# A change to a kernel

A Trainium2 kernel in raw Bass. Each change is traced through the code before it is run; then its result is given, and at the end why.

## The inputs

From the reference program:

~~~python
D_MODEL = 1024
BATCH = 1
SEQ = 1024
DEPTH = 2
CTX_LEN = 256
GRID_W = 64
HEAD_DIM = 64
ROPE_BASE = 10000.0
EPS = 1e-6
NEG_INF = -1e30
ATTN_SCALE = HEAD_DIM ** -0.5
Q_BLOCK = 128
N_EVEN = (DEPTH + 1) // 2
N_ODD = DEPTH // 2
A_HEADS = 8
A_KV_HEADS = 2
A_GROUP = A_HEADS // A_KV_HEADS
WINDOW = 128
A_WIDTH = A_HEADS * HEAD_DIM
B_HEADS = 4
B_VDIM = 2 * HEAD_DIM
B_WIDTH = B_HEADS * B_VDIM
EVEN_SPLITS = (A_WIDTH, A_KV_HEADS * HEAD_DIM, A_KV_HEADS * HEAD_DIM, A_WIDTH,
               B_HEADS * 2 * HEAD_DIM, B_HEADS * 2 * HEAD_DIM, B_WIDTH, B_WIDTH)
EVEN_IN = sum(EVEN_SPLITS)
G_HEADS = 4
G_DK = (D_MODEL // 2) // G_HEADS
G_DV = D_MODEL // G_HEADS
G_RANK = 16
G_TAU = 16.0
G_CHUNK = 64
ODD_SPLITS = (G_HEADS * G_DK, G_HEADS * G_DK, G_HEADS * G_DV, G_HEADS * G_DV, G_RANK, G_RANK)
ODD_IN = sum(ODD_SPLITS)
DEPTH_2 = 1
CHUNK = 64
N_META = 16
POOL_GROUPS = 4
POOL_WINDOWS = (2, 4, 8, 16)
POOL_WIDTH = D_MODEL // 4
CONV_WIDTH = D_MODEL // 4
def setup_inputs(seed=0):
    out = dict(first_inputs(seed))
    for name, value in second_inputs(seed + 1).items():
        if name != "x":
            out[name + "_2"] = value
    return out
def setup_inputs(seed=0):
    import zlib
    import numpy as np
    out = dict(_drawn_inputs(seed))
    spreads = {}
    factors = {'a_q_norm': 8.0,
     'a_k_norm': 8.0,
     'a_sink': 8.0,
     'b_q_norm': 4.919,
     'b_k_norm': 5.105,
     'b_lambda_q1': 44.842,
     'b_lambda_k1': 4.551,
     'b_lambda_q2': 3.817,
     'b_lambda_k2': 2.972,
     'b_subln': 3.238,
     'gla_ba_f': 3.615,
     'gla_ba_b': 3.732,
     'norm1_g_2': 3.06,
     'pool_b_2': 23.271,
     'conv_b_2': 17.583,
     'conv_ln_g_2': 17.068,
     'conv_ln_b_2': 29.606,
     'router_g_b_2': 17.62,
     'router_e_b_2': 41.978,
     'final_g_2': 8.013,
     'norm2_g_2': 6.32}
    for name, (base, spread) in spreads.items():
        noise = np.random.default_rng([zlib.crc32(name.encode()), seed]).standard_normal(out[name].shape)
        drawn = base * np.exp(spread * noise) if base else spread * noise
        out[name] = jnp.asarray(drawn.astype(out[name].dtype))
    for name, factor in factors.items():
        out[name] = (out[name] * factor).astype(out[name].dtype)
    return out
~~~

## The kernel

This version passes the check below. Parts that the changes do not touch are left out, as marked.

~~~python
from contextlib import ExitStack
import itertools
import numpy as np
import concourse.bass as bass
from concourse import mybir
F32 = mybir.dt.float32
F32R = mybir.dt.float32r
BF16 = mybir.dt.bfloat16
ALU = mybir.AluOpType
ACT = mybir.ActivationFunctionType
AX = mybir.AxisListType.X
P = 128
D = 1024
KD = D // P
T = 1024
# ... lines 16 to 27 left out
GC = 64
GH, GDK, GDV = 4, 128, 256
# ... lines 30 to 52 left out
def shape_constants():
# ... lines 54 to 68 left out
    rows, cols = tok // 64, tok % 64
    ang = np.zeros((P, T), np.float32)
    for d in range(P):
        pos = rows if d % HD < 32 else cols
# ... lines 73 to 104 left out
ROUTE_WIDTHS = [("before", P), ("tile_end", 7), ("tile_at", 16), ("spare_off", 16), ("tile_no", 15), ("bound", NTILE + 1), ("column", P),
                ("token_hi", 2 * NTT), ("token_lo", 1), ("order", 4)]
# ... lines 107 to 127 left out
        self.eng, self.sem, self.n = eng, sem, 0
# ... lines 129 to 132 left out
def phase(nc, ctx):
    mine = []
    def sb(name, shape, dt=F32):
        return ctx.enter_context(nc.sbuf_tensor(f"{name}_{nc_tag(nc)}", shape, dt))
    def ps(name, shape, dt=F32):
        return ctx.enter_context(nc.psum_tensor(f"{name}_{nc_tag(nc)}", shape, dt))
    def sem(name):
        if not name.startswith("gp_"):
            mine.append(ctx.enter_context(nc.semaphore(f"{name}_{nc_tag(nc)}")))
            return mine[-1]
        return nc.alloc_semaphore(f"{name}_{nc_tag(nc)}")
# ... lines 144 to 167 left out
def setup_phase(nc, E, dram):
    with ExitStack() as ctx:
        sb, ps, sem = phase(nc, ctx)
# ... lines 171 to 176 left out
        sq = sb("squares", [P, 2, META + NT1])
# ... lines 178 to 186 left out
        def _(eng):
            eng.dma_start(E.par[:], dram["params"]).then_inc(par_in, 16)
            for i in range(0, KD, 2):
                eng.dma_start(tiles[:, i, :], dram["adaln_w0"][i][:, 0:2 * D]).then_inc(w_in[i], 16)
            eng.dma_start(E.con[:], dram["consts"]).then_inc(con_in, 16)
            for i in range(0, KD, 2):
                eng.dma_start(E.X[:, i, X0:X0 + NT1], dram["x0"][:, i, :]).then_inc(x_in[i], 16)
            eng.dma_start(E.mask32[:], dram["masks"]).then_inc(mask_in, 16)
        @block.scalar
        def _(eng):
            for i in range(1, KD, 2):
                eng.dma_start(tiles[:, i, :], dram["adaln_w0"][i][:, 0:2 * D]).then_inc(w_in[i], 16)
            eng.wait_ge(par_in, 16)
            eng.activation(sg[:], col(E.par, PARAM_AT, "cond"), ACT.Exp, scale=-1.0).then_inc(asteps, 1)
            eng.dma_start(E.X[:, :, 0:META], dram["meta"]).then_inc(meta_in, 16)
            for i in range(1, KD, 2):
                eng.dma_start(E.X[:, i, X0:X0 + NT1], dram["x0"][:, i, :]).then_inc(x_in[i], 16)
# ... lines 204 to 273 left out
class Weights:
    def __init__(self, nc, ctx, dram, ring=3, loaded=0):
        tag = nc_tag(nc)
        self.dram, self.ring, self.loaded = dram, ring, loaded
# ... lines 278 to 287 left out
class GlaFront:
    def __init__(self, nc, ctx, E):
        tag = nc_tag(nc)
        def sb(name, shape, dt=F32):
            return ctx.enter_context(nc.sbuf_tensor(f"{name}_{tag}", shape, dt))
        self.rank, self.wa = sb("rank", [RANK_ROWS, NT1], F32R), sb("wa", [RANK_ROWS, GH * GDK], F32R)
# ... lines 294 to 297 left out
        self.M2, self.A2, self.CUM2 = (at(2 * NT1 * i, 2 * NT1).rearrange("p (d n) -> p d n", d=2) for i in range(3))
# ... lines 299 to 301 left out
    def decay_sums(self, eng, g):
        M, CUM = self.M2[:, g % 2, :], self.CUM2[:, g % 2, :]
# ... lines 304 to 309 left out
    def decay_to_end(self, eng, g):
        M, CUM = self.M2[:, g % 2, :], self.CUM2[:, g % 2, :]
# ... lines 312 to 314 left out
    def exps(self, eng, chain, g):
        M, A, CUM = self.M2[:, g % 2, :], self.A2[:, g % 2, :], self.CUM2[:, g % 2, :]
        eng.activation(self.dec[:, g % 4, :], self.bl[:, g % 4, :], ACT.Exp, scale=GLA_SCALE)
        eng.activation(A[:, 0:T], CUM[:, 0:T], ACT.Exp, scale=GLA_SCALE)
        chain(eng.activation(M, M, ACT.Exp, scale=GLA_SCALE))
# ... lines 320 to 324 left out
def gemm_phase(nc, E, wts, jobs, feed, adaln=None, decay_rows=None, spill=None, restore=None, sums=False, branch=None, front=None):
    with ExitStack() as ctx:
        sb, ps, sem = phase(nc, ctx)
# ... lines 328 to 332 left out
        wdram, NSTG, stage, whi, wlo = wts.dram, wts.ring, wts.stage, wts.hi, wts.lo
        NA = 4 if "gate" in kinds else 2
# ... lines 335 to 347 left out
        if feed.norm is not None:
            rstd = feed.norm.sums_of
            ss_done, mean_ready, rstd_ready = sem("square_sums_done"), sem("square_mean_ready"), sem("norm_rstd_ready")
# ... lines 351 to 353 left out
        if sums:
            sq = sb("squares", [P, 3, 512])
# ... lines 356 to 375 left out
        if "rope" in kinds:
# ... lines 377 to 384 left out
            tab_in, xg_ready, aux_done, rope_done, ms_ready, rs_ready = (
# ... lines 386 to 388 left out
        if "gate" in kinds:
# ... lines 390 to 393 left out
            gate_in = [sem(f"gp_gate_loaded{i}") for i in range(4)]
# ... lines 395 to 428 left out
        if front is not None:
# ... lines 430 to 436 left out
            raw = [fr.A2[0:RANK_ROWS, 0, :], fr.CUM2[0:RANK_ROWS, 0, 0:GH * GDK]]
            raw_hi = [fr.A2[0:RANK_ROWS, 1, :], fr.CUM2[0:RANK_ROWS, 1, 0:GH * GDK]]
# ... lines 439 to 447 left out
        for i, j in enumerate(jobs):
            if j.kind == "gate":
# ... lines 450 to 492 left out
        def _(eng):
# ... lines 494 to 513 left out
            if adaln is not None:
# ... lines 515 to 517 left out
                for f in range(4 * KD):
                    if f >= 2:
                        eng.wait_ge(ring_used, 2 * (f - 1))
                    eng.dma_start(ring[:, f % 2, :], adaln["gate"][f] if f < KD else adaln["w"][f - KD]).then_inc(ring_in[f % 2], 16)
            if "gate" in kinds:
                for i, j in enumerate(jobs):
                    if j.kind == "gate":
                        for t, (off, w) in enumerate(j.tiles):
                            if i >= 2:
                                eng.wait_ge(free[(i - 2) % NA], free_before[i - 2] + t + 1)
                            eng.dma_start(gts[i % 2][t], halves(j.a.gates[:, off:off + w])).then_inc(gate_in[2 * (i % 2) + t], 16)
        @block.scalar
        def _(eng):
# ... lines 531 to 549 left out
            def roots(i):
                for t, (off, n) in enumerate(jobs[i].tiles):
# ... lines 552 to 555 left out
                    eng.activation(rs[:, 0:n], aux[0][:, 0:n], ACT.Ln, scale=1.0 / HD, bias=E.eps[:]).then_inc(ms_ready, 1)
                    eng.wait_ge(ms_ready, r + 1)
# ... lines 558 to 565 left out
            def mean_root(t):
                off, n = feed.tiles[t]
                eng.wait_ge(ss_done, t + 1)
# ... lines 569 to 584 left out
            def squares(i):
                for t, (off, n) in enumerate(jobs[i].tiles):
                    x = E.X[:, jobs[i].a.f, X0 + off:X0 + off + n]
                    eng.wait_ge(free[i % NA], free_before[i] + t + 1)
                    if i == 0:
                        eng.activation(E.sums[:, X0 + off:X0 + off + n], x, ACT.Square).then_inc(sq_ready, 1)
                    else:
                        if i >= 2:
                            eng.wait_ge(summed, tiles_before[i - 2] + t + 1)
                        eng.activation(sq[:, t, 0:n], x, ACT.Square).then_inc(sq_ready, 1)
# ... lines 595 to 619 left out
            for i, j in enumerate(jobs):
                if sums and i >= 1:
                    squares(i - 1)
# ... lines 623 to 630 left out
                if j.kind != "gate":
                    next_w(i)
                a = acc[i % NA]
                for t, (off, n) in enumerate(j.tiles):
# ... lines 635 to 666 left out
                    elif j.kind == "gate" and j.a.last:
                        eng.wait_ge(gated, 4 * j.a.f + 2 + t + 1)
                        eng.activation(halves(j.a.hi[:, j.a.f, off:off + n]), merged(t, n), ACT.Copy).then_inc(m_hi, 1)
                if j.kind == "gate":
# ... lines 671 to 698 left out
            if sums:
                squares(NJ - 1)
# ... lines 701 to 707 left out
        def _(eng):
# ... lines 709 to 900 left out
            def log_sigmoid_part(p):
                d, off, n = z_pieces[p]
                eng.wait_ge(ln_done, p + 1)
                eng.scalar_tensor_tensor(fr.M2[:, d, off:off + n], z_part[p % 2][:, 0:n], 0.0, fr.A2[:, d, off:off + n],
# ... lines 905 to 921 left out
            for i, j in enumerate(jobs):
                if last_job[j.w] == i and j.w + 2 < NW and j.kind != "gate":
# ... lines 924 to 929 left out
                for t, (off, n) in enumerate(j.tiles):
# ... lines 931 to 959 left out
                    elif j.kind == "gate":
                        q = order[i, t]
                        eng.wait_ge(mm, done(i, t))
                        eng.wait_ge(gate_in[2 * (i % 2) + t], 16 * (i // 2 + 1))
                        m, gate, x = merged(t, n), gts[i % 2][t], halves(src)
                        if j.a.first:
                            if q >= 6:
                                eng.wait_ge(m_lo, q // 6 * 2 - 2 + t + 1)
                            eng.tensor_tensor(m, x, gate, ALU.mult).then_inc(free[i % NA], 1)
                            eng.wait_ge(free[i % NA], free_before[i] + t + 1)
                        else:
# ... lines 971 to 973 left out
                            eng.tensor_tensor(halves(gtmp[:, 0:n]), x, gate, ALU.mult).then_inc(free[i % NA], 1)
                            eng.wait_ge(free[i % NA], free_before[i] + t + 1)
                            eng.tensor_tensor(m, m, halves(gtmp[:, 0:n]), ALU.add).then_inc(gated, 1)
                if j.kind == "gate" and j.a.last:
# ... lines 978 to 982 left out
                if last_job[j.w] == i and j.w + 2 < NW and j.kind == "gate":
# ... lines 984 to 1009 left out
        def _(eng):
# ... lines 1011 to 1045 left out
            if feed.norm is not None:
                for t, (off, n) in enumerate(feed.tiles):
                    eng.matmul(acc[1][:, t, 0:n], col(E.con, CONST_AT, "ones"), feed.norm.sums_of(off, n),
                               start=True, stop=True).then_inc(ss_done, 1)
# ... lines 1050 to 1113 left out
class Chunk:
    def __init__(self, q, k, v, gate, out, units, sinks=None, frow=None, vcols=None):
        self.q, self.k, self.v, self.gate, self.out, self.units = q, k, v, gate, out, units
        self.sinks, self.frow, self.vcols = sinks, frow, vcols
class ChunkInputs:
    def __init__(self, nc, ctx, NT, NK):
        tag = nc_tag(nc)
        self.qs, self.kh, self.kl = (ctx.enter_context(nc.sbuf_tensor(f"{n}_{tag}", [P, 2, m, NT], F32R))
                                     for n, m in (("q_stack", 2), ("k_hi", NK), ("k_lo", NK)))
        self.vraw = ctx.enter_context(nc.sbuf_tensor(f"v_raw_{tag}", [P, NT], F32))
        self.gate = ctx.enter_context(nc.sbuf_tensor(f"gate_{tag}", [P, 2, NT], F32))
        self.qk_in, self.gate_in = ([nc.alloc_semaphore(f"{n}_loaded{i}_{tag}") for i in range(2)] for n in ("qk", "gate"))
        self.v_in = nc.alloc_semaphore(f"v_loaded_{tag}")
# ... lines 1127 to 1137 left out
    def load_gate(self, ch, c):
        return self.gate[:, c % 2, :], ch.gate, self.gate_in[c % 2]
def attention_phase(nc, E, NT, chunks, mode, inputs, restore=()):
    diff, fox, sink = mode == "diff", mode == "fox", mode == "sink"
    with ExitStack() as ctx:
        sb, ps, sem = phase(nc, ctx)
# ... lines 1144 to 1146 left out
        qs, kh, kl, vraw, gate = inputs.qs, inputs.kh, inputs.kl, inputs.vraw, inputs.gate
        qk_in, v_in, gate_in = inputs.qk_in, inputs.v_in, inputs.gate_in
# ... lines 1149 to 1154 left out
        on = sb("o_n", [P, 4, 2, P])
# ... lines 1156 to 1170 left out
        ss_ready, ms_ready, root_ready = sem("o_square_ready"), sem("o_mean_ready"), sem("o_root_ready")
# ... lines 1172 to 1239 left out
        def _(eng):
            def gated(m):
# ... lines 1242 to 1244 left out
                if m == outs_before[c]:
                    eng.wait_ge(gate_in[c % 2], 16 * (c // 2 + 1))
                n = P * u.rows
                o = oT[:, c % 2, u.q0:u.q0 + n]
                eng.tensor_tensor(o, o, gate[:, c % 2, u.q0:u.q0 + n], ALU.mult).then_inc(out_ready, 1)
# ... lines 1250 to 1290 left out
        def _(eng):
# ... lines 1292 to 1309 left out
            def root(i):
# ... lines 1311 to 1323 left out
                eng.activation(r, r, ACT.Ln, scale=1.0 / P, bias=E.eps[:]).then_inc(ms_ready, 1)
                eng.wait_ge(ms_ready, i + 1)
# ... lines 1326 to 1563 left out
class Wide:
    def __init__(self, chunk, pair, side, qh, ql, blocks, pieces, out, gate=None, frow=None, sinks=None):
        self.chunk, self.pair, self.side, self.qh, self.ql = chunk, pair, side, qh, ql
        self.blocks, self.pieces, self.out, self.gate, self.frow, self.sinks = blocks, pieces, out, gate, frow, sinks
def wide_attention_phase(nc, E, NT, units, keys, values, sink, consts, into=None, ahead=(), early={}):
    with ExitStack() as ctx:
        sb, ps, sem = phase(nc, ctx)
# ... lines 1571 to 1574 left out
        VS, CS, R, QS = min(NV, 2), min(NCK, 3), 4 if sink else 2, 4
# ... lines 1576 to 1587 left out
        if sink:
            gate, sel_raw, sel = sb("gate", [64, 3, 512]), sb("select_raw", [P, P]), sb("select", [P, P], F32R)
            nsc, es = sb("neg_sink_raw", [P, 8]), sb("sink_exp", [P, 2, 4])
        SP = [ps(f"scores{i}", [P, 512]) for i in range(3)]
        ST = [ps(f"scores_t{i}", [P, 512]) for i in range(2)]
# ... lines 1593 to 1601 left out
        gate_in = [sem(f"gate_loaded{i}") for i in range(3)]
# ... lines 1603 to 1648 left out
        def _(eng):
# ... lines 1650 to 1679 left out
            def load_gate(n):
                if n >= 3:
                    eng.wait_ge(out_ready, n - 2)
                for i in range(NP):
                    eng.dma_start(part(gate[:, n % 3, :], i), units[n].gate[i]).then_inc(gate_in[n % 3], 16)
# ... lines 1685 to 1774 left out
        def _(eng):
# ... lines 1776 to 1803 left out
            def output(n):
# ... lines 1805 to 1818 left out
                eng.wait_ge(gate_in[s], 16 * NP * (n // 3 + 1))
                eng.tensor_tensor(o, o, gate[:, s, :], ALU.mult).then_inc(out_ready, 1)
# ... lines 1821 to 1881 left out
        def _(eng):
# ... lines 1883 to 1893 left out
            def pre(n, i):
# ... lines 1895 to 1904 left out
                s, c, cols = SP[p % 3], u.chunk % CS, slice(P * h, P * h + P)
                qx, kx = (qs, kh) if sink else (q2, kl)
                ins = eng.matmul(s[:, 0:k1 - k0], qx[:, n % QS, cols], kx[:, c, k0:k1], start=True, stop=True)
# ... lines 1908 to 1929 left out
                                   start=False, stop=False, skip_group_check=True)
                    else:
                        eng.matmul(s[:, c0:c0 + mw], E.mask[:, 0:P], E.mask[:, m0:m0 + mw], start=False, stop=False,
                                   skip_group_check=True)
                eng.matmul(s[:, c0:512], kl[:, c, tok:tok + P], q2[:, n % QS, c0:512], start=False, stop=True).then_inc(st_done, 1)
            def add_sinks(n):
                if n >= 2:
                    eng.wait_ge(o_read, n - 1)
                eng.matmul(O[n % 2][:], sel[:], q2[:, n % QS, :], start=True, stop=False, skip_group_check=True)
            def pv(n, b):
                u, q = units[n], blocks_before[n] + b
                tok, w, c0, _, _ = u.blocks[b]
                eng.wait_ge(exped, q + 1)
                if fox and b == 0 and n >= 2:
                    eng.wait_ge(o_read, n - 1)
                eng.matmul(O[n % 2][:, c0:512], v1[0:w, u.pair % VS, u.side, tok // P, :], pT[0:w, q % 3, c0:512],
                           start=fox and b == 0, stop=b == len(u.blocks) - 1, skip_group_check=True).then_inc(pv_done, 1)
            for g in range(NG):
                values_t(0, g)
            for i in range(len(units[0].pieces)):
                pre(0, i)
            if NU > 1:
                for i in range(len(units[1].pieces)):
                    pre(1, i)
            rows_t(0)
            if sink:
                eng.wait_ge(sel_ready, 1)
            eng.wait_ge(ones_set, 2)
            for n, u in enumerate(units):
                B = len(u.blocks)
                if n == first_of_pair[u.pair]:
                    eng.wait_ge(t_copied, t_no["v", u.pair, NG - 1] + 1)
                scores_t(n, 0)
                if sink:
                    add_sinks(n)
                for b in range(B):
                    if b + 1 < B:
                        scores_t(n, b + 1)
                    if b == 0:
                        for vg in values_at[n]:
                            values_t(*vg)
                        if n + 1 < NU:
                            rows_t(n + 1)
                    for i in pieces_at(n, b):
                        pre(n + 2, i)
                    pv(n, b)
def gla_phase(nc, E, dram, fr):
    with ExitStack() as ctx:
        sb, ps, sem = phase(nc, ctx)
        NB, NX, NCB, NCH = NT1 // P, T // P, CTX // P, NT1 // GC
        NS = NB - 1
        ST, OX = sb("states", [P, 2, NX, GDV]), sb("o_x", [P, 2, 2, T])
        RUN, k, vraw = fr.run, fr.k, fr.vraw
        q = sb("q", [P, T])
        gate = sb("gate", [P, 2, T])
        v = sb("v", [P, 2, NB, GDV])
        M2, A2, CUM2, dec, dec2 = fr.M2, fr.A2, fr.CUM2, fr.dec, fr.dec2
        QQ, KD = sb("q_decayed", [P, 2, 2, NX, 3, GC]), sb("k_decayed", [P, 2, 2, T])
        KC = sb("k_to_chunk_end", [P, 2, 2, NB, GC])
# ... lines 1989 to 1994 stand in the diff
        AB, OPB = [ps(f"state_att{i}", [P, 512]) for i in range(2)], [ps(f"o_p{i}", [P, 512]) for i in range(2)]
        (qk_in, v_in, z_done, z_read, ln_done, cum_done, e_done, k2_done, kq_done, t_done,
         t_copied, ds_done, state_done, att_done, att_read, att_ready, o_done, o_copied, sq_done, ss_done, ms_ready, rs_done,
         out_done, steps, asteps) = (sem(n) for n in (
             "qk_loaded", "v_loaded", "z_done", "z_read", "ln_done", "cum_done", "exps_done",
             "k_to_end_ready", "kq_done", "t_done", "t_copied", "ds_done", "state_done", "att_done", "att_read", "att_ready",
             "o_done", "o_copied", "sq_done", "ss_done", "mean_square_ready", "rs_done", "out_done", "dve_steps", "act_steps"))
        gate_in, stored = sem("gp_gate_loaded"), sem("gp_stored")
        load_exp_ln(nc)
        block = ctx.enter_context(nc.Block())
        NVG, NKG = 5, 3
        TG = NVG + 2 * NKG
        @block.sync
        def _(eng):
            eng.dma_start(q[:], dram["q"](0)).then_inc(qk_in, 16)
            for h in range(1, GH):
                eng.wait_ge(t_done, TG * (h - 1) + NVG)
                eng.dma_start(vraw[:], dram["v"](h)).then_inc(v_in, 16)
                eng.wait_ge(kq_done, 2 * h)
                eng.dma_start(k[:], dram["k"](h)).then_inc(qk_in, 16)
                eng.dma_start(q[:], dram["q"](h)).then_inc(qk_in, 16)
            eng.wait_ge(qk_in, 32 * GH - 16)
# ... lines 2017 to 2025 stand in the diff
                                  OX[:, h % 2, :, 512 * t:512 * t + 512]).then_inc(stored, 16)
            eng.wait_ge(stored, 32 * GH)
        @block.scalar
        def _(eng):
            chain = Chain(eng, asteps)
            def log1p(g):
                A = A2[:, g % 2, :]
                eng.wait_ge(z_done, g - 1)
                eng.wait_ge(kq_done, g - 1)
                chain(eng.activation(A, Z[:].rearrange("p b n -> p (b n)")[:, 0:NT1], ACT.Abs))
                chain(eng.activation(A, A, ACT.Exp, scale=-1.0))
                eng.activation(A, A, ACT.Ln, bias=1.0).then_inc(ln_done, 1)
            def exps(g):
                eng.wait_ge(cum_done, g - 1)
                fr.exps(eng, chain, g).then_inc(e_done, 1)
            def copy_group(h, i):
                eng.wait_ge(t_done, TG * h + i + 1)
                if i < NVG:
                    if i == 0 and h >= 2:
                        eng.wait_ge(o_done, NX * (h - 1))
                    ins = eng.activation(v[:, h % 2, 2 * i:2 * i + 2, :].rearrange("p b f -> p (b f)"), TR[:], ACT.Copy)
                else:
                    d, j = divmod(i - NVG, NKG)
                    nb = min(4, NB - 4 * j)
                    if i == NVG and h >= 1:
                        eng.wait_ge(state_done, 2 * NS * h)
                    ins = eng.activation(K2T[:, d, 4 * j:4 * j + nb, :].rearrange("p b f -> p (b f)"), TR[:, 0:nb * P], ACT.Copy)
                ins.then_inc(t_copied, 1)
            def out(h, p):
                n = h * NX + p
                eng.wait_ge(o_done, n + 1)
                if p == 0 and h >= 2:
                    eng.wait_ge(stored, 32 * (h - 1))
                eng.activation(OX[:, h % 2, :, p * P:(p + 1) * P],
                               OPB[n % 2][:, 0:256].rearrange("p (e c) -> p e c", e=2), ACT.Copy).then_inc(o_copied, 1)
            def squares(h, t):
# ... lines 2062 to 2069 stand in the diff
                if 2 * h + t:
                    eng.wait_ge(out_done, 2 * h + t)
                eng.activation(rs, Z[:, t, :], ACT.Ln, scale=1.0 / GDV, bias=E.eps[:]).then_inc(ms_ready, 1)
                eng.wait_ge(ms_ready, 2 * h + t + 1)
                eng.activation(rs, rs, ACT.Exp, scale=-0.5).then_inc(rs_done, 1)
            for i in range(TG):
                copy_group(0, i)
            for h in range(GH):
                more = h + 1 < GH
                if more:
                    log1p(2 * h + 2)
                    log1p(2 * h + 3)
                for p in range(NX):
                    if more:
                        copy_group(h + 1, p)
                    out(h, p)
                    if more and p == 1:
                        exps(2 * h + 2)
                    if more and p == 3:
                        exps(2 * h + 3)
                    if h >= 1 and p == 0:
                        squares(h - 1, 0)
# ... lines 2092 to 2104 stand in the diff
            chain = Chain(eng, steps)
            chain(eng.memset(AT[:], 0.0))
            def log_sigmoid(g):
                eng.wait_ge(ln_done, g - 1)
                eng.scalar_tensor_tensor(M2[:, g % 2, :], Z[:].rearrange("p b n -> p (b n)")[:, 0:NT1], 0.0,
                                         A2[:, g % 2, :], ALU.min, ALU.subtract).then_inc(z_read, 1)
                eng.wait_ge(z_read, g - 1)
            def sums(g):
                chain(fr.decay_sums(eng, g))
            def to_end(g):
                chain(fr.chunk_totals(eng, g))
                fr.decay_to_end(eng, g).then_inc(cum_done, 1)
            def halves(x):
                return x.rearrange("p (b j t) -> p b j t", j=2, t=GC)
            def chunk_decay(g, j):
                return dec[:, g % 4, :].rearrange("p (b j) -> p b j", j=2)[:, :, j]
            def keys(g):
                h, d = divmod(g, 2)
                s, near, far = h % 2, 1 - d, d
                if h >= 1:
                    eng.wait_ge(e_done, g - 1)
                if d == 1 and h >= 2:
                    eng.wait_ge(ss_done, 2 * h - 2)
                if d == 0:
                    if h >= 1:
                        eng.wait_ge(qk_in, 32 * h + 16)
                    if h >= 2:
                        eng.wait_ge(o_done, NX * (h - 1))
                if h >= 1:
                    eng.wait_ge(t_done, TG * (h - 1) + NVG + NKG * (d + 1))
                kv, mv = halves(k[:]), halves(M2[:, d, :])
                chain(eng.tensor_tensor(KC[:, s, d, :, :], kv[:, :, far, :], mv[:, :, far, :], ALU.mult))
                eng.tensor_tensor(K2[:, d, :, near, :], kv[:, :, near, :], mv[:, :, near, :], ALU.mult)
                eng.tensor_tensor(K2[:, d, :, far, :], KC[:, s, d, :, :],
                                  chunk_decay(g, near).unsqueeze(2).to_broadcast([P, NB, GC]), ALU.mult).then_inc(k2_done, 1)
            def queries(g):
                h, d = divmod(g, 2)
                s, near, far = h % 2, 1 - d, d
                if g == 0:
                    eng.wait_ge(qk_in, 16)
                eng.tensor_tensor(dec2[:, g % 4, :], chunk_decay(g, 0), chunk_decay(g, 1), ALU.mult)
                for j in (near, far):
                    ins = eng.scalar_tensor_tensor(QQ[:, s, d, :, 2 * j, :], halves(q[:])[:, :, j, :], GDK ** -0.5,
                                                   halves(A2[:, d, 0:T])[:, :, j, :], ALU.mult, ALU.mult)
                    if j == near:
                        chain(ins)
                eng.tensor_tensor(QQ[:, s, d, :, 1, :], QQ[:, s, d, :, 2 - 2 * d, :],
                                  chunk_decay(g, far)[:, 0:NX].unsqueeze(2).to_broadcast([P, NX, GC]), ALU.mult)
                eng.tensor_tensor(KD[:, s, d, :], k[:, 0:T], CUM2[:, d, 0:T], ALU.mult).then_inc(kq_done, 1)
            def states(h):
                eng.wait_ge(kq_done, 2 * h + 2)
                for n in range(NS):
                    for d in range(2):
                        c = chunk_order(d, NX, NCB)[n]
                        i = 2 * (NS * h + n) + d
                        eng.wait_ge(ds_done, i + 1)
                        dsp = AB[i % 2][:, 0:GDV]
                        if n == 0:
                            ins = eng.tensor_copy(RUN[:, d, :], dsp)
                        else:
                            src = RUN[:, d, :] if n < NCB else ST[:, d, n - NCB, :]
                            eng.wait_ge(state_done, i - 1)
                            ins = eng.scalar_tensor_tensor(ST[:, d, n - NCB + 1, :], src, dec2[:, (2 * h + d) % 4, c:c + 1], dsp,
                                                           ALU.mult, ALU.add)
                        ins.then_inc(state_done, 1)
                    if n in (4, 8) and h + 1 < GH:
                        log_sigmoid(2 * h + 1 + n // 4)
            def attend(h, p):
                n = h * NX + p
                eng.wait_ge(att_done, n + 1)
                eng.copy_predicated(AT[:, n % 2, :, :].rearrange("p d c -> p (d c)"),
                                    col(E.con, CONST_AT, "causal", 0, 2 * P).bitcast(mybir.dt.int32),
                                    AB[n % 2][:, 0:2 * P]).then_inc(att_read, 1)
                eng.wait_ge(att_read, n + 1)
                if n >= 2:
                    eng.wait_ge(o_done, n - 1)
                eng.tensor_tensor(ATS[:, n % 2, :], AT[:, n % 2, 0, :], AT[:, n % 2, 1, :], ALU.add).then_inc(att_ready, 1)
            def finish(h, t):
                eng.wait_ge(rs_done, 2 * h + t + 1)
                eng.wait_ge(gate_in, 16 * (h + 1))
                cols = slice(512 * t, 512 * t + 512)
                for e in range(2):
# ... lines 2187 to 2193 stand in the diff
            queries(1)
            for h in range(GH):
                more = h + 1 < GH
                f, b = 2 * h + 2, 2 * h + 3
                states(h)
                for p in range(NX):
                    attend(h, p)
                    if more and p == 0:
                        sums(f)
                    if more and p == 1:
                        to_end(f)
                    if more and p == 2:
                        sums(b)
                    if more and p == 3:
                        to_end(b)
                        keys(f)
                    if more and p == 4:
# ... lines 2211 to 2218 stand in the diff
                finish(GH - 1, t)
        @block.tensor
        def _(eng):
            ident = col(E.con, CONST_AT, "ident")
            def group(h, i):
                number = TG * h + i
                if number >= 1:
                    eng.wait_ge(t_copied, number)
                if i < NVG:
                    if i == 0 and h >= 1:
                        eng.wait_ge(v_in, 16 * h)
                    for b in range(2):
                        for e in range(2):
                            ins = eng.transpose(TR[:, (2 * b + e) * P:(2 * b + e + 1) * P],
                                                vraw[:, e, (2 * i + b) * P:(2 * i + b + 1) * P], ident)
                else:
                    d, j = divmod(i - NVG, NKG)
                    eng.wait_ge(k2_done, 2 * h + d + 1)
                    for b in range(4 * j, min(4 * j + 4, NB)):
                        ins = eng.transpose(TR[:, (b - 4 * j) * P:(b - 4 * j + 1) * P],
                                            K2[:, d, b, :, :].rearrange("p j t -> p (j t)"), ident)
                ins.then_inc(t_done, 1)
            def z(g):
                h, d = divmod(g, 2)
                if g >= 3:
                    eng.wait_ge(z_read, g - 2)
                if d == 0 and h >= 3:
                    eng.wait_ge(ms_ready, 2 * h - 4)
                for t, (off, n) in enumerate(TILES1):
                    ins = fr.z(eng, Z[:, t, 0:n], g, off, n)
                ins.then_inc(z_done, 1)
            def state(h, n, d):
                c = chunk_order(d, NX, NCB)[n]
                i = 2 * (NS * h + n) + d
                if i >= 2:
                    eng.wait_ge(state_done, i - 1)
                eng.matmul(AB[i % 2][:, 0:GDV], K2T[:, d, c, :], v[:, h % 2, c, :], start=True, stop=True).then_inc(ds_done, 1)
            def att(h, p):
                n, s = h * NX + p, h % 2
                if p == 0:
                    eng.wait_ge(state_done, 2 * NS * (h + 1))
                    eng.wait_ge(kq_done, 2 * (h + 1))
                elif n >= 2:
                    eng.wait_ge(att_read, n - 1)
                a = AB[n % 2]
                for d in range(2):
                    eng.matmul(a[:, P * d:P * d + P], KD[:, s, d, p * P:(p + 1) * P], QQ[:, s, d, p, 0:3:2, :],
                               start=True, stop=True, skip_group_check=True)
                    rows, cols = slice(GC * d, GC * d + GC), slice(GC + GC * d, GC + GC * d + GC)
                    ins = eng.matmul(a[rows, cols], KC[:, s, d, p, :], QQ[:, s, d, p, 2 - 2 * d, :],
                                     start=True, stop=True, skip_group_check=True)
                ins.then_inc(att_done, 1)
            def o(h, p):
                n, s = h * NX + p, h % 2
                eng.wait_ge(att_ready, n + 1)
                if n >= 2:
                    eng.wait_ge(o_copied, n - 1)
                for e in range(2):
                    acc, es = OPB[n % 2][:, P * e:P * e + P], slice(P * e, P * e + P)
                    eng.matmul(acc, v[:, s, p, es], ATS[:, n % 2, :], start=True, stop=False, skip_group_check=True)
                    for d in range(2):
                        pos = p if d == 0 else NX - 1 - p
                        ins = eng.matmul(acc, ST[:, d, pos, es], QQ[:, s, d, p, d:d + 2, :], start=False, stop=d == 1,
                                         skip_group_check=True)
                ins.then_inc(o_done, 1)
# ... lines 2284 to 2289 stand in the diff
            for i in range(TG):
                group(0, i)
            for h in range(GH):
                more = h + 1 < GH
                eng.wait_ge(t_copied, TG * (h + 1))
                for n in range(NS):
                    if more and n in (0, 5):
                        z(2 * h + 2 + n // 5)
                    for d in range(2):
                        state(h, n, d)
                att(h, 0)
                for p in range(NX):
                    if p + 1 < NX:
                        att(h, p + 1)
                    if more:
                        group(h + 1, p)
# ... lines 2306 to 2316 stand in the diff
    return [nx + c for c in reversed(range(nctx))] + list(reversed(range(nx)))
def moe_phase(nc, E, dram):
    with ExitStack() as ctx:
        sb, ps, sem = phase(nc, ctx)
        NS, R = 5, 8
        flat = E.X[:].rearrange("p k n -> p (k n)")
        NU_ROWS = 3
        rows_of = [sb(f"token_rows{i}", [P, D])[:] for i in range(1)]
        xs = flat[:, 8 * D:10 * D].rearrange("p (t n) -> p t n", n=D)
        yt = flat[:, 0:2 * D].rearrange("p (t n) -> p t n", n=D)
        yg = flat[:, 2 * D:8 * D].rearrange("p (t r n) -> p t r n", r=2, n=D)
        ht = sb("h_tokens", [P, NTT, D])
        fgain = sb("final_rows", [P, D])
        rows_of += [fgain[:]]
        stage = sb("expert_stage", [P, NS, D])
        rows_of += [stage[:, NS - 1, :]]
        whi, wlo = sb("expert_hi", [P, R, D], F32R), sb("expert_lo", [P, R, D], F32R)
        uhi, ulo = sb("slots_hi", [P, 2, D], F32R), sb("slots_lo", [P, 2, D], F32R)
        silu_hid = sb("silu_hidden", [P, 4, EH])
        silu, hid = silu_hid[:, 0:2, :], silu_hid[:, 2:4, :]
        lgt = silu_hid[0:20, :, :].rearrange("p a n -> p (a n)")
        hhi, hlo = sb("hidden_hi", [P, 2, EH], F32R), sb("hidden_lo", [P, 2, EH], F32R)
        wr, rc = sb("router_w", [P, KD, 20]), sb("route_consts", [P, ROUTE_N])
        ss, rstd, fss, frs = (sb(n, [P, NTT]) for n in ("sum_sq", "rstd", "final_sum_sq", "final_rstd"))
        lg = sb("logits", [P, NTT, 20])
        first = sb("first", [P, NTT, 4])
        ge, sel_t, tok_at, col_hot = (
            flat[:, 2 * D + 512 * a:2 * D + 512 * b].rearrange("p (i n) -> p i n", i=2 * NTT) for a, b in ((0, 1), (1, 2), (2, 3), (3, 5)))
        sel_t, tok_at, col_hot = sel_t[:, :, 0:NTILE], tok_at.bitcast(BF16)[:, :, 0:2 * NTILE], col_hot.bitcast(BF16)
        tile_no, column = sb("slot_tile_no", [P, 2 * NTT]), sb("slot_column", [P, 2 * NTT])
        before_b, ones_b, msum_b = sb("before_b", [P, P], BF16), sb("ones_b", [P, P], BF16), sb("mask_b", [P, NTT, NE], BF16)
        inv_f, inv = sb("slot_token_f", [P, NTILE]), sb("slot_token", [P, NTILE], mybir.dt.uint32)
        s1, s2, t4, ex, gs = (sb(n, [P, NTT, 4]) for n in ("sel1", "sel2", "tmp4", "ex", "gsel"))
        m, rem, sm, gw, v1, v2 = (sb(n, [P, NTT]) for n in ("m", "rem", "sm", "gw", "v1", "v2"))
        m1, m2, slot, tmp = (sb(n, [P, NTT, NE]) for n in ("mask1", "mask2", "slot", "slot_tmp"))
        cw = sb("comb_w", [P, 2, NTT])
        cnt, over, incl, adj = (sb(n, [P, NE]) for n in ("count", "spare", "spare_sum", "spare_at"))
        cmp = sb("count_over", [P, NE, 7])
        sl = sb("slot_of", [P, 2, NTT])
        second_f, place = sb("second_choice", [P, NTILE]), sb("slot_place", [P, NTILE], mybir.dt.uint32)
        tcmp = flat[0:1, 2 * D + 2560:2 * D + 2560 + NSPARE * NE].rearrange("p (s e) -> p s e", e=NE)
        tsum, texp = sb("spare_count", [1, NSPARE]), sb("spare_expert", [1, NSPARE], mybir.dt.int32)
        TX, YP = ps("slots_t", [P, D]), ps("expert_out", [P, D])
        UP, HT = [ps(f"expert_up{i}", [P, 512]) for i in range(2)], ps("hidden_t", [P, 512])
        LG, LGT, POS, INV, CNT = HT[:, 0:NTT * 20], UP, UP[1], UP[0], HT[:, 256:256 + NE]
        TF = [TX, YP]
        wr_in, small_in, wr_ready, t_done, copied, squared, ms_ready, rs_ready, half_done, half_copied, logits_done = (
            sem(n) for n in ("router_loaded", "small_loaded", "router_ready", "transposed", "copied", "squared",
                             "mean_square_ready", "rstd_ready", "logits_t_done", "logits_t_copied", "logits_done"))
        x_in, x_out, masks_ready, pos_done, places_ready, inverse_done, inverse_ready, experts_ready, u_ready = (
            sem(n) for n in ("exp_in", "exp_out", "masks_ready", "positions_done", "places_ready", "inverse_done",
                             "inverse_ready", "experts_ready", "u_ready"))
        u_stored = [sem(f"token_rows_stored{i}") for i in range(NU_ROWS)]
        w_in = [sem(f"expert_loaded{i}") for i in range(NS)]
        w_hi, w_lo, used = sem("expert_hi_ready"), sem("expert_lo_ready"), sem("expert_used")
        u_hi, u_lo, h_t, silu_done, h_ready, h_hi, h_lo, y_ready = (sem(n) for n in (
            "slots_hi_ready", "slots_lo_ready", "hidden_t_done", "silu_done", "hidden_ready", "hidden_hi_ready",
            "hidden_lo_ready", "expert_out_ready"))
        slots_cleared, fgain_in = sem("slots_cleared"), sem("final_gain_loaded")
        xs_in, y_out = [sem(f"gp_slots_loaded{i}") for i in range(2)], [sem(f"gp_expert_stored{i}") for i in range(2)]
# ... lines 2377 to 2398 left out
        def _(eng):
            eng.dma_start(wr[:], dram["router_w"]).then_inc(wr_in, 16)
            eng.dma_start(rc[:], dram["route"]).then_inc(small_in, 16)
            expert = {}
            for n, (j, i) in enumerate(units):
                if n == NS - 1:
                    for t in range(NTT):
                        eng.wait_ge(u_ready, t + 1)
                        eng.dma_start(dram["normed"][P * t:P * t + P, :], rows_of[t % NU_ROWS]).then_inc(u_stored[t % NU_ROWS], 16)
                    for s in range(NU_ROWS):
                        eng.wait_ge(u_stored[s], 16 * ((NTT - s + NU_ROWS - 1) // NU_ROWS))
                    eng.dma_start(fgain[:], dram["final_row"].to_broadcast([P, D])).then_inc(fgain_in, 16)
                if n >= NS:
                    eng.wait_ge(w_lo, n - NS + 1)
                if j < NE:
                    src = dram["exp_w"][j][:, D * i:D * i + D]
                else:
# ... lines 2416 to 2419 left out
                    src = dram["exp_w"][bass.ds(expert[j], 1)].rearrange("e p n -> p (e n)")[:, D * i:D * i + D]
                eng.dma_start(stage[:, n % NS, :], src).then_inc(w_in[n % NS], 16)
            def expert_rows(t):
                rows = dram["expert_out"][:, :].rearrange("(r t p) n -> t p r n", r=2, p=P)
# ... lines 2424 to 2429 left out
            for t in range(NTT):
# ... lines 2431 to 2434 left out
                eng.dma_start(dram["y"][P * t:P * t + P, :], ht[:, t, :]).then_inc(E.y_stored, 16)
            eng.wait_ge(E.y_stored, 16 * NTT)
        @block.gpsimd
        def _(eng):
            def slots_in(j):
                if j >= 2:
                    eng.wait_ge(t_done, NTT + j - 1)
                eng.indirect_dma_start(
                    out=xs[:, j % 2, :], out_offset=None, in_=dram["normed"][:, :],
                    in_offset=bass.IndirectOffsetOnAxis(ap=inv[:, j:j + 1], axis=0),
                    bounds_check=T - 1, oob_is_err=False).then_inc(xs_in[j % 2], 16)
            def expert_out(j):
                eng.wait_ge(y_ready, j + 1)
                eng.indirect_dma_start(
                    out=dram["expert_out"][:, :], out_offset=bass.IndirectOffsetOnAxis(ap=place[:, j:j + 1], axis=0),
# ... lines 2450 to 2467 left out
        def _(eng):
# ... lines 2469 to 2489 left out
            eng.activation(rstd[:], ss[:], ACT.Ln, scale=1.0 / D, bias=E.eps[:]).then_inc(ms_ready, 1)
            eng.wait_ge(ms_ready, 1)
# ... lines 2492 to 2581 left out
            chain(eng.tensor_copy(before_b[:], col(rc, ROUTE_AT, "before")))
# ... lines 2583 to 2785 left out
def build(nc, d):
    TAGS.update(n=0, used=[])
    with ExitStack() as ctx:
        def sb(name, shape, dt=F32):
            return ctx.enter_context(nc.sbuf_tensor(name, shape, dt))
# ... lines 2791 to 2798 left out
        def split_tiles(c, width):
            return [c.enter_context(nc.sbuf_tensor(f"act_{n}_{nc_tag(nc)}", [P, KD, width], F32R)) for n in ("hi", "lo")]
# ... lines 2801 to 2832 left out
        with ExitStack() as c:
# ... lines 2834 to 2844 left out
            gemm_phase(nc, E, wts,
                       [Job(n, 0, KD, (hi, lo, 0), TILES1, kind[f][0], out=R1[f] if kind[f][0] == "rope" else P1[f], **kind[f][1])
                        for n, f in enumerate(order)], modulated(0, hi, lo), adaln=dict(w=d["adaln_w1"], gate=d["adaln_g0"], cond=d["cond"]))
# ... lines 2848 to 2860 left out
        for g in range(2):
            for i in range(10):
# ... lines 2863 to 2873 left out
                units.append(Wide(g, 0, g, four(R1[2 * g:2 * g + 2, 0]), four(R1[2 * g:2 * g + 2, 1]), wide, pieces,
                                  four(O1[2 * g:2 * g + 2]), gate=four(P1[6 + 2 * g:8 + 2 * g]), sinks=4 * g))
# ... lines 2876 to 2900 left out
        gla_phase(nc, E, dict(
            q=lambda h: P2[h][:, 0:T], k=lambda h: P2[4 + h],
            v=lambda h: P2[8 + 2 * h:10 + 2 * h].rearrange("e p n -> p e n"),
            gate=lambda h: P2[16 + 2 * h:18 + 2 * h, :, 0:T].rearrange("e p n -> p e n"),
# ... lines 2905 to 2956 left out
        with ExitStack() as c:
# ... lines 2958 to 2966 left out
            for f in range(KD):
                for b, (k0, k1) in enumerate(((0, 2), (2, 4), (4, 8))):
                    jobs.append(Job(f, k0, k1, (hi, lo, k0), XT, "gate", f=f, first=b == 0, last=b == 2,
# ... lines 2970 to 3053 left out
~~~

## The check

Each version is built for the chip and then run in the instruction-level simulator with its race detector on. The run must end, and the outputs must be finite and agree with the reference within bounds. A version can fail by a data race, a semaphore race, a deadlock, NaN or inf, wrong values, a read of memory that it has not written, or a refusal by the build. The simulator fills memory that was never written with NaN and refuses most reads of bytes that still belong to an earlier tile. The race detector takes semaphore waits and drains, with what follows from them, as order. Queue order serves between TensorE's matmuls and transposes, except in the row-tile case below; on another engine it does not order a compute instruction's write after an earlier compute instruction's read, whatever the distance. It also counts as data races, when nothing orders them, two engines on one PSUM bank and 32-partition quadrant, reads included; two matmuls from different row tiles of one tiling mode into one bank and quadrant; and two Pool instructions in which different Q7 cores both read or both write the same 16 partitions, the cores being counted from each operand's start partition. A wait on an engine's compute instruction covers its earlier compute instructions. Most reads of SBUF or PSUM bytes last written under another tensor's name are refused, padding included.

## Change 1, to the kernel above

~~~diff
--- before.py
+++ after.py
@@ -1989,6 +1989,7 @@
         K2, K2T = sb("k_to_end", [P, 2, NB, 2, GC]), sb("k_to_end_t", [P, 2, NB, GDK])
         AT, ATS = sb("att", [P, 2, 2, P]), sb("att_sum", [P, 2, P])
         rs = fr.root
+        last_gate = M2.rearrange("p d n -> p (d n)")[:, 0:2 * T].rearrange("p (e n) -> p e n", e=2)
         sq = K2[:, 1].rearrange("p b j t -> p (b j t)")[:, 0:1024].rearrange("p (e n) -> p e n", e=2)
         Z = ps("z", [P, 3, 512])
         TR = ps("tr", [P, 512])
@@ -2017,9 +2018,13 @@
         @block.gpsimd
         def _(eng):
             for h in range(GH):
-                if h >= 1:
-                    eng.wait_ge(out_done, 2 * h)
-                eng.dma_start(gate[:], dram["gate"](h)).then_inc(gate_in, 16)
+                if h < GH - 1:
+                    if h >= 1:
+                        eng.wait_ge(out_done, 2 * h)
+                    eng.dma_start(gate[:], dram["gate"](h)).then_inc(gate_in, 16)
+                if h == GH - 2:
+                    eng.wait_ge(kq_done, 2 * GH)
+                    eng.dma_start(last_gate, dram["gate"](GH - 1)).then_inc(gate_in, 16)
                 for t in range(2):
                     eng.wait_ge(out_done, 2 * h + t + 1)
                     eng.dma_start(dram["out"](h)[:, :, 512 * t:512 * t + 512],
@@ -2062,8 +2067,8 @@
                 eng.wait_ge(o_copied, NX * h + 4 * t + 4)
                 if t == 0:
                     eng.wait_ge(t_done, TG * min(h + 2, GH))
-                if t == 1:
-                    eng.wait_ge(ss_done, 2 * h + 1)
+                if 2 * h + t:
+                    eng.wait_ge(ss_done, 2 * h + t)
                 eng.activation(sq[:], OX[:, h % 2, :, 512 * t:512 * t + 512], ACT.Square).then_inc(sq_done, 1)
             def root(h, t):
                 eng.wait_ge(ss_done, 2 * h + t + 1)
@@ -2092,13 +2097,15 @@
                     if h >= 1 and p == 2:
                         squares(h - 1, 1)
                         root(h - 1, 0)
-                    if h >= 1 and p == 7:
+                    if h >= 1 and p == (7 if more else 4):
                         root(h - 1, 1)
+                    if not more and p == 5:
+                        squares(h, 0)
                 if more:
                     for i in range(NX, TG):
                         copy_group(h + 1, i)
+            squares(GH - 1, 1)
             for t in range(2):
-                squares(GH - 1, t)
                 root(GH - 1, t)
         @block.vector
         def _(eng):
@@ -2187,7 +2194,8 @@
                     o = OX[:, h % 2, e, cols]
                     ins = eng.scalar_tensor_tensor(o, o, col(E.par, PARAM_AT, "out_norm", e), rs, ALU.mult, ALU.mult)
                 chain(ins)
-                eng.tensor_tensor(OX[:, h % 2, :, cols], OX[:, h % 2, :, cols], gate[:, :, cols], ALU.mult).then_inc(out_done, 1)
+                g = gate if h < GH - 1 else last_gate
+                eng.tensor_tensor(OX[:, h % 2, :, cols], OX[:, h % 2, :, cols], g[:, :, cols], ALU.mult).then_inc(out_done, 1)
             keys(0)
             keys(1)
             queries(0)
@@ -2211,8 +2219,10 @@
                         queries(f)
                     if more and p == 5:
                         keys(b)
-                    if h >= 1 and p in (6, 7):
+                    if h >= 1 and more and p in (6, 7):
                         finish(h - 1, p - 6)
+                    if not more and p in (4, 6):
+                        finish(h - 1, (p - 4) // 2)
                 if more:
                     queries(b)
             for t in range(2):
@@ -2284,6 +2294,8 @@
             def sum_squares(h, t):
                 eng.wait_ge(sq_done, 2 * h + t + 1)
                 eng.wait_ge(z_read, min(2 * h + 6, 2 * GH) - 2)
+                if h == GH - 1:
+                    eng.wait_ge(ms_ready, 2 * h + t - 1)
                 for e in range(2):
                     ins = eng.matmul(Z[:, t, :], col(E.con, CONST_AT, "ones"), sq[:, e, :], start=e == 0, stop=e == 1)
                 ins.then_inc(ss_done, 1)
@@ -2306,11 +2318,12 @@
                     o(h, p)
                     if h >= 1 and p in (1, 3):
                         sum_squares(h - 1, p // 2)
+                    if not more and p == 6:
+                        sum_squares(h, 0)
                 if more:
                     for i in range(NX, TG):
                         group(h + 1, i)
-            for t in range(2):
-                sum_squares(GH - 1, t)
+            sum_squares(GH - 1, 1)
 def chunk_order(d, nx, nctx):
     if d == 0:
         return [nx + c for c in range(nctx)] + list(range(nx))
~~~

### Trace

1. The hunks, in order.
 - A view `last_gate` over the first 2*T columns of `M2`, shaped [P, 2, 1024].
 - Pool queue: heads 0 to 2 still load `gate`. In head 2, after `wait_ge(kq_done, 2 * GH)`, a second load fills `last_gate`. Both add 16 to `gate_in`.
 - ACT `squares`: the wait on `ss_done` becomes `2 * h + t` for every pass but the first.
 - ACT loop: in head 3, `root(2, 1)` moves to p=4 and `squares(3, 0)` to p=5. `squares(3, 1)` and both roots come last.
 - `finish`: chooses `gate` or `last_gate`.
 - Vector loop: in head 3, `finish(2, 0)` runs at p=4 and `finish(2, 1)` at p=6.
 - PE `sum_squares`: head 3 also waits on `ms_ready`.
 - PE loop: `sum_squares(3, 0)` runs at p=6 of head 3, and `sum_squares(3, 1)` last.

2. View shape. `M2` is built by "p (d n) -> p d n" with d=2 from a flat span of 2*NT1 columns, so regrouping it is contiguous. `TILES1`, `NB` and `CTX_LEN` imply NT1 = 1280: 2560 columns, of which 2048 are taken. `last_gate[:, :, cols]` is [P, 2, 512], the same shape as the `gate` slice. Both are fp32 SBUF operands on the Vector engine. No allocation is added.

3. Does the DMA into `last_gate` overwrite `M2` while it is still needed? The printed users in `gla_phase` are `log_sigmoid` (write), `sums`/`to_end`, `exps` (ACT writes M) and `keys` (reads `mv`). The last of them has g=7: `exps(7)` at head 2, then `keys(7)` at p=5 on Vector, which waits `e_done` 6. `queries(7)` follows head 2's p loop and raises `kq_done` to 8. That Vector completion covers `keys(7)`, and through its `e_done` wait the ACT exps. The load waits for 8, so it comes after all of these. In head 3 `more` is false, so nothing there touches `M2` but the new gate read. Closed by `eng.wait_ge(kq_done, 2 * GH)`.

4. The Pool queue and the count of `gate_in`, by hand.
 - h=0: load `gate(0)`, total 16; stores after `out_done` 1 and 2.
 - h=1: wait `out_done` 2, load `gate(1)`, total 32; stores after 3 and 4.
 - h=2: wait `out_done` 4, issue `gate(2)` (to 48), wait `kq_done` 8, issue `last_gate` (to 64), then stores after 5 and 6.
 - h=3: no load; stores after 7 and 8.
 Readers: `finish(h, t)` waits `gate_in >= 16 * (h + 1)`, so `finish(2, 0)` waits for 48 and `finish(3, 0)` for 64.

5. Can the wait for 48 be met by increments of the wrong load? That asks whether `gate(2)` must have landed before `last_gate` is issued. Between them Pool waits only for `kq_done` 8, raised by `queries(7)`. On Vector, the work between `finish(1, 1)` at head 2's p=7 (which gives `out_done` 4 and releases `gate(2)`) and `queries(7)` contains no wait on `gate_in`. The first wait for 48 is in `finish(2, 0)`, at head 3's p=4, after `queries(7)`. Pool waits on no load completion in between. So `gate(2)` and `last_gate` can be in flight together on one semaphore.

6. Does sharing the Pool queue order them? The Trainium skill's DMA page says two DMAs through one engine or queue are not ordered in completion; it also warns that two in-flight DMAs on one semaphore let a threshold pass before the earlier one has fully landed. With 32 reached, `gate(2)` may contribute some of its 16 and `last_gate` the rest, reaching 48 with part of `gate` still holding head 1. Thus `wait_ge(gate_in, 48)` can be met by either load's increments. Before the change, `gate(3)` was issued only after `out_done` 6, which follows the 48 wait, so each threshold had a single possible source. The change removes that order for head 3's load only. This is a real finding.

7. Other shared counters. `stored`: out(3, 0) waits for 64, and head 2's stores need `out_done` 5, from `finish(2, 0)` at p=4 after `attend(3, 4)`. PE's `o(3, 2)` through `o_copied` places `out(3, 0)` earlier, so the wait for 64 precedes those stores. `kq_done` and `out_done` have Vector as their only incrementer.

8. `sq` and Z. `squares(3, 0)` waits `ss_done` 6, so `sum_squares(2, 1)` has read `sq`. `squares(3, 1)` waits 7. `sum_squares(3, 0)` writes Z bank 0 after `ms_ready` 5, the read in `root(2, 0)`; `sum_squares(3, 1)` waits 6, the read in `root(2, 1)`. No overlap there.

9. Does the new interleaving hang in head 3? `root(2, 1)` at ACT p=4 waits `out_done` 5, from `finish(2, 0)` at Vector p=4. That needs `rs_done` 5 from ACT p=2, and `attend(3, 4)` before it needs only PE `att(3, 4)`. ACT then runs `squares(3, 0)` at p=5, and PE takes `sq_done` 7 at p=6. `finish(2, 1)` needs `rs_done` 6, already ahead of it on ACT. The tail goes `squares(3, 1)`, `root(3, 0)` on `out_done` 6, `root(3, 1)` on 7. No cycle forms. Pool waits for `kq_done` 8 before head 2's stores, but `queries(7)` needs none of those stores.

10. `rs` is one buffer, and the printed `out_done` wait of `root` protects it at 5, 6 and 7. OX slots alternate by head, so head 3's squares use slot 1 while `finish(2, ...)` writes slot 0.

11. Weighing: aliasing, banks and progress close. What remains is the unordered pair of loads incrementing `gate_in`, with the 48 wait between their totals. It does not depend on timing in the program's order relation, so the detector should report it. Stale gate data would be the consequence, behind the semaphore report. The forecast is a semaphore race on `gate_in`.

Verdict before the run: it fails with a semaphore race (chance of passing: 7 in 100).

### Result

The version failed with a semaphore race.

~~~text
SemaphoreRace: DVE (I-14015) waits for semaphore $146 gp_gate_loaded_299 >= 48, which can be met by Pool (I-13165) (incremented it to 48) and also by Pool (I-13167) (incremented it to 64): on hardware the wait may pass after either.
~~~

## Trying a fix

Steps 5 and 6 found it. The message's 48 is `finish(2, t)` on DVE; Pool I-13165 is the `gate(2)` load and I-13167 the `last_gate` load, which raises `gp_gate_loaded_299` to 64. The repair needs `gate(2)` to have landed before Pool issues `last_gate`; one Pool wait supplies that.

~~~diff
--- before.py
+++ after.py
@@ -2025,4 +2025,5 @@
                 if h == GH - 2:
                     eng.wait_ge(kq_done, 2 * GH)
+                    eng.wait_ge(gate_in, 16 * (GH - 1))
                     eng.dma_start(last_gate, dram["gate"](GH - 1)).then_inc(gate_in, 16)
                 for t in range(2):
~~~

Pool now waits for all three `gate` loads, 48 in total, before the load that reaches 64. That last increment is therefore ordered after the increments which `finish(2, t)` counts, so its wait is sound. The new wait depends only on loads already issued and cannot hang; no semaphore or space is added. The `stored`, `sq` and Z orders hold when recounted. The main risk is a second fault hidden in left-out lines. Chance of passing: 91 in 100.

The patched version passed the check.

The run confirms that `eng.wait_ge(gate_in, 16 * (GH - 1))` removes the semaphore race and that the simulated run ends with correct outputs; the patched version was not run on a chip. The patch cures the fault. It gives up only the overlap of the `gate(2)` and `last_gate` loads. The sentence that begins "The repair needs" is too strong: counting the two loads on separate semaphores would also serve.

## Why change 1 failed

The rule for a wait for at least a count: an increment that it does not count is safe when ordered after the wait, or after the increments that it counts. Before the change, the load for head 3 came after `out_done` 6, and so after the wait for 48. Change 1 kept neither order, and by the Trainium skill's DMA page a shared queue supplies none. On a chip, `finish(2, 0)` could have read parts of `gate` still holding head 1's data. That is not run.

The trace in hindsight. Steps 5 and 6 decided it, and the counts of step 4 hold. In step 9, "needs only PE `att(3, 4)`" leaves out a wait: `attend(3, 4)` also waits for `o_done` 27, from `o(3, 2)`, which PE issues before `att(3, 4)`, so the conclusion of step 9 stands. Step 2's NT1 = 1280 rests partly on left-out lines, though the printed `NVG` of 5 groups of two 128-column blocks agrees. The patched version keeps the `last_gate` alias and the head 3 order, which supports steps 3 and 7 to 10 as far as the check goes.

To carry over. When a load is issued earlier than before but keeps the semaphore of the load in front of it, check whether some wait for that first load's full count is ordered before the second is issued; a shared DMA queue does not supply that order.
